# A change to a kernel

A Trainium2 kernel in raw Bass. Each change is traced through the code before it is run; then its result is given, and at the end why.

## The inputs

From the reference program:

~~~python
D_MODEL = 1024
BATCH = 1
SEQ = 128
DEPTH = 2
DEC_BATCH = 1
DEC_SEQ = 256
PAST_LEN = 128
GRID_W = 64
N_MIXERS = 2
N_HYENA_LAYERS = (DEPTH + 1) // 2
N_ATTN_LAYERS = DEPTH // 2
SHORT_CONV = 3
FILTER_HIDDEN = 64
N_BANDS = 16
POS_EMB_DIM = 1 + 2 * N_BANDS
DECAY_TARGET = 1e-2
FAST_DECAY_PCT = 0.3
SLOW_DECAY_PCT = 1.5
N_HEADS = 16
HEAD_DIM = D_MODEL // N_HEADS
WIN_ROWS = 8
WIN_COLS = 16
Q_BLOCK = 128
N_GROUPS = 4
EXPERTS_PER_GROUP = 4
N_EXPERTS = N_GROUPS * EXPERTS_PER_GROUP
TOP_K = 2
D_EXPERT = 512
DEEPNORM_ALPHA = (2 * DEPTH) ** 0.25
DEEPNORM_BETA = (8 * DEPTH) ** -0.25
LN_EPS = 1e-5
kernel_name = 'hybrid_hyena_natten_hmoe_diffusion_step'
~~~

The reference program's inputs, by name, type and shape:

~~~text
x_prompt: float32 [1, 128, 1024]
x_sample: float32 [1, 256, 1024]
cache_k: float32 [1, 1, 16, 128, 64]
cache_v: float32 [1, 1, 16, 128, 64]
c: float32 [1, 1024]
c_ctx: float32 [1024]
w_ada: float32 [2, 1024, 6144]
b_ada: float32 [2, 6144]
ln_g: float32 [2, 2, 1024]
ln_b: float32 [2, 2, 1024]
hy_w_in: float32 [1, 1024, 3072]
hy_b_in: float32 [1, 3072]
hy_conv_w: float32 [1, 3, 3072]
hy_conv_b: float32 [1, 3072]
hy_f_w1: float32 [1, 33, 64]
hy_f_b1: float32 [1, 64]
hy_f_w2: float32 [1, 64, 64]
hy_f_b2: float32 [1, 64]
hy_f_w3: float32 [1, 64, 2048]
hy_f_freq: float32 [1, 64]
hy_decay: float32 [1, 2048]
hy_d: float32 [1, 1024]
hy_w_out: float32 [1, 1024, 1024]
hy_b_out: float32 [1, 1024]
na_w_qkv: float32 [1, 1024, 3072]
na_b_qkv: float32 [1, 3072]
na_rpb: float32 [1, 16, 15, 31]
na_w_out: float32 [1, 1024, 1024]
na_b_out: float32 [1, 1024]
moe_w_group: float32 [2, 1024, 4]
moe_b_group: float32 [2, 4]
moe_w_expert: float32 [2, 1024, 16]
moe_b_expert: float32 [2, 16]
moe_w_up: float32 [2, 16, 1024, 1024]
moe_w_down: float32 [2, 16, 512, 1024]
~~~

## The kernel

This version passes the check below. Parts that the changes do not touch are left out, as marked.

~~~python
import itertools
import math
from contextlib import ExitStack
import numpy as np
import concourse.bass as bass
from concourse import mybir
D = 1024
KT = D // 128
PROMPT, SAMPLE = 128, 256
TOK = PROMPT + SAMPLE
TT = TOK // 128
COND = [0, 1, 1]
DEPTH = 2
HEADS, DH = 16, 64
# ... lines 15 to 19 left out
SLOT_TOK = 32
MAX_NB = TOK // SLOT_TOK
MAX_BLOCKS = 2 * TOK // SLOT_TOK + EXPERTS
FH, FEAT = 64, 33
ALPHA = (2 * DEPTH) ** 0.25
LN_EPS = 1e-5
PAD = TOK + 3
SEQ_AT = [(0, PROMPT, 1), (PROMPT, TOK, PROMPT + 2)]
TILE_AT = [1, PROMPT + 2, PROMPT + 2 + 128]
NEG = -1.0e30
RING = 6
EXTRA = 5
ADA_W, IN_W, OUT_W, QKV_W = 12, 6, 2, 6
MOE_W = 3 * EXPERTS
COND_SEG = [("cond0", 0, 0), ("cond1", 0, 1), ("cond2", 0, 2), ("cond3", 0, 3), ("cond4", 0, 11),
            ("cond5", 1, 0), ("cond6", 1, 1), ("cond7", 1, 2), ("cond8", 1, 3)]
DOTS = [[4, 5, 6, 7, 8, 9, 10], [4, 5, 6, 7, 8, 9, 10, 11]]
# ... lines 37 to 44 stand in the diff
def place_weights():
    free, held, last, loads = list(range(RING)), [], {}, {}
    for name in LOAD_ORDER:
        n = PIECES.get(name, 1)
        W_AT[name] = len(W_SLOT)
        if name.startswith("moe"):
            turn = free + [RING + 1, RING + 2, RING, RING + 3, RING + 4]
            slots = [turn[s % len(turn)] for s in range(MOE_W)]
            free = [s for s in slots[-len(turn):] if s < RING]
        else:
            slots = []
            for _ in range(n):
                slots.append(free.pop(0))
                (held if name.startswith("sb") else free).append(slots[-1])
            if name in LAST_DOTS:
                free.append(held.pop())
        for slot in slots:
            loads[slot] = loads.get(slot, 0) + 1
            W_SLOT.append(slot)
            W_COUNT.append(loads[slot])
            W_PREV.append(last.get(slot))
            last[slot] = len(W_SLOT) - 1
place_weights()
def ending(l):
    return [(f"out{l}_00", 1), (f"out{l}_01", 1), (f"out{l}_10", 1), (f"xf{l}_0", 2), (f"out{l}_11", 1), (f"logit{l}_0", 1), (f"tok{l}_0", 2),
            (f"out{l}_20", 1), (f"xf{l}_1", 2), (f"out{l}_21", 1), (f"logit{l}_1", 1), (f"tok{l}_1", 2),
            (f"gf{l}", 1), (f"xf{l}_2", 2), (f"logit{l}_2", 1), (f"tok{l}_2", 2), (f"rank{l}", 1)]
G_AT = {}
_at = 0
for _name, _n in [("mlp0", 1), ("decay0", 1), ("decay1", 1), ("mlp1", 1), ("decay2", 1), ("decay3", 1),
                  ("cond0", 1), ("filt0", 4), ("cond0_sum", 1), ("cond1", 1), ("filt1", 4), ("cond1_sum", 1),
                  ("cond2", 1), ("filt2", 4), ("cond2_sum", 1), ("cond3", 1), ("cond3_sum", 1), ("xm0", 8),
                  *[p for s in range(IN_W) for p in ((f"in_{s}", 4), *([(f"filtK{q}", 4) for q in range(3)] if s == 0 else []))
                    if s < 5],
# ... lines 79 to 85 stand in the diff
def bank_of(g):
    if g in APART:
        return APART[g]
    shift = 0
    for first, fixed, bank in (("out0_00", "xf0_2", 4), ("xm1_0", "xm1_0", 0), ("out1_00", "xf1_2", 4)):
        if g >= G_AT[first]:
            shift = bank - G_AT[fixed] % 8
    return (g + shift) % 8
V_ADA, V_CC, V_CS, V_BQK = 0, 96, 104, 112
V_BIN, V_CW, V_CB = 128, 152, 224
V_LNG, V_LNB = 248, 280
V_COLS = 312
MLP_W1, MLP_W2, MLP_COL = TOK, TOK + FH, TOK + 3 * FH
MLP_COLS = MLP_COL + 3
DFT_COLS = 2560
MC_TRI, MC_ONES, MC_PREF = 0, 128, 256
# ... lines 102 to 144 left out
def side_by_side(A, feat, cols):
# ... lines 146 to 152 left out
    for half in range(2):
        mlp[0:FH, MLP_W2 + half * FH:MLP_W2 + (half + 1) * FH] = A["hy_f_w2"][0]
# ... lines 155 to 171 left out
def build(nc, A, y_prompt, y_sample, new_k, new_v):
# ... lines 173 to 177 left out
    with ctx:
# ... lines 179 to 181 left out
        RA = RING * 16384
        RX0 = RA + 12288 + 12384
        RTOK = RX0 + 12384
        RK = RTOK + 12288
        RM = RK + 24576
# ... lines 187 to 190 left out
        hT = at("hT", [128, KT, TOK], RA)
# ... lines 192 to 210 left out
        tok = at("tok", [128, TT, D], RTOK)
# ... lines 212 to 237 left out
        bv = at("bv", [128, D], RM + 8192)
# ... lines 239 to 303 left out
        ps = [ctx.enter_context(nc.psum_tensor(f"bank{i}", [128, 512], f32)) for i in range(8)]
# ... lines 305 to 308 left out
        group_ready = sem("group_ready")
        evacuated = [sem(f"evacuated{b}") for b in range(8)]
        first_in, x_in, filt_in, rows_in, rows_moe_in, moe_in, att_in, dft_in = (
            sem(n) for n in ("first_in", "x_in", "filt_in", "rows_in", "rows_moe_in", "moe_in", "att_in", "dft_in"))
# ... lines 313 to 351 left out
        def bank_spans(t):
            if t < 2:
                return [(bank_at(t, o), slice(256 * o, 256 * o + 256)) for o in range(4)]
            return [(ps[6 + h][:, :], slice(512 * h, 512 * h + 512)) for h in range(2)]
        def w_view(i, k, n):
            return ring[W_SLOT[i]][:, :].rearrange("p (k n) -> p k n", k=k)
        def cond_rows(l):
            return ring[W_SLOT[W_AT[f"sb{l}"]]]
        def wait_weights(eng, i):
            eng.wait_ge(w_loaded[W_SLOT[i]], 16 * W_COUNT[i])
        def wait_group(eng, g):
            eng.wait_ge(group_ready, g + 1)
        def wait_evacuated(eng, g):
            eng.wait_ge(evacuated[g % 8], g // 8 + 1)
# ... lines 366 to 369 left out
        def _(sp):
            def last_group(j):
                for seg, _, _ in COND_SEG:
                    if j == W_AT[seg]:
                        return G_AT[seg]
                for l in range(DEPTH):
                    if 0 <= j - W_AT[f"out{l}"] < OUT_W:
                        return G_AT[f"out{l}_2{j - W_AT[f'out{l}']}"]
                for s in range(IN_W):
                    if j == W_AT[f"in_{s}"]:
                        return G_AT[f"in_{s}"] + 3
                for s in range(QKV_W):
                    if j == W_AT[f"qkv_{s}"]:
                        return G_AT["qk"] + 4 * s + 3 if s < 4 else G_AT["v"] + TT * (s - 4) + TT - 1
            def wait_slot_free(i):
# ... lines 385 to 387 left out
                for l in range(DEPTH):
                    m = W_AT[f"moe{l}"]
# ... lines 390 to 392 left out
                    if j == W_AT[f"sb{l}"]:
                        sp.wait_ge(dot_done, len(DOTS[0]) + l * len(DOTS[1]))
                        return
                    for r, n in enumerate(DOTS[l]):
                        if j == W_AT[f"dot{l}_{n}"]:
                            sp.wait_ge(dot_done, l * len(DOTS[0]) + r + 1)
                            return
                sp.wait_ge(group_ready, last_group(j) + 1)
            def load(i, src, k):
                wait_slot_free(i)
                sp.dma_start(w_view(i, k, 4096 // k), src.rearrange("(k p) n -> p k n", p=128)
# ... lines 404 to 411 left out
            def experts(l):
                up, down = A["moe_w_up"][l], A["moe_w_down"][l]
                first = W_AT[f"moe{l}"]
                def piece(i, src):
                    sp.dma_start(w_view(i, 4, 1024), src.rearrange("o (k p) n -> p (o k) n", p=128)
                                 ).then_inc(w_loaded[W_SLOT[i]], 16)
                S = moe_sems[l]
                def wait_used(i):
                    e, c = divmod(i, 3)
# ... lines 421 to 425 left out
                for i in range(MOE_W):
                    e, c = divmod(i, 3)
# ... lines 428 to 431 left out
                    if e < FIRST:
                        who = slice(e, e + 1)
# ... lines 434 to 440 left out
                    elif i == RING or i == RING + 1:
                        sp.wait_ge(group_ready, G_AT[f"out{l}_21"] + 1)
                        if l == 1:
                            sp.wait_ge(kv_out, 32)
                    elif i == RING + 2:
                        sp.wait_ge(group_ready, G_AT[f"tok{l}_2"] + 2)
# ... lines 447 to 459 left out
            def cond(k):
                seg, l, n = COND_SEG[k]
                load(W_AT[seg], A["w_ada"][l][:, n * 512:(n + 1) * 512], 8)
            def load_named(name):
# ... lines 464 to 466 left out
                elif name == "in_0":
                    i = W_AT[name]
                    wait_slot_free(i)
                    for b, landed in enumerate((in0_half, w_loaded[W_SLOT[i]])):
                        sp.dma_start(w_view(i, 8, 512)[:, 4 * b:4 * b + 4, :],
                                     A["hy_w_in"][0][512 * b:512 * b + 512, 0:512].rearrange("(k p) n -> p k n", p=128)).then_inc(landed, 16)
                elif kind == "in":
                    load(W_AT[name], A["hy_w_in"][0][:, int(n) * 512:(int(n) + 1) * 512], 8)
                elif kind == "qkv":
                    load(W_AT[name], A["na_w_qkv"][0][:, int(n) * 512:(int(n) + 1) * 512], 8)
                elif kind.startswith("dot"):
                    l = int(kind[3:])
                    r = 512 * (int(n) - DOTS[l][0])
                    load(W_AT[name], A[f"k_ada{l}"][r:r + 512, :], 4)
                else:
                    i = W_AT[name]
# ... lines 483 to 487 left out
            sp.dma_start(dabs[0:1, :], bass.AP(A["hy_decay"].tensor, A["hy_decay"].offset, [[0, 1], [1, 2 * D]])).then_inc(dabs_in, 16)
            for d in range(2):
                sp.dma_start(fw3[d * FH:(d + 1) * FH, :], A["hy_f_w3"][0][:, d * D:(d + 1) * D]).then_inc(filt_in, 16)
            cond(0)
            cond(1)
            cond(2)
            cond(3)
            sp.dma_start(x[:, 0, :], A["x_prompt"][0]).then_inc(x_in, 16)
            sp.dma_start(x[:, 1:3, :], A["x_sample"][0].rearrange("(t p) d -> p t d", p=128)).then_inc(x_in, 16)
            for name in LOAD_ORDER[LOAD_ORDER.index("in_0"):LOAD_ORDER.index("out0")]:
                load_named(name)
                if name == "in_0":
                    sp.dma_start(dft[:], A["k_dft"]).then_inc(dft_in, 16)
                    sp.wait_ge(group_ready, G_AT["decay3"] + 1)
                    sp.dma_start(skip[:], bass.AP(A["hy_d"].tensor, A["hy_d"].offset, [[0, 128], [1, D]])).then_inc(dft_in, 16)
            for s in range(OUT_W):
# ... lines 504 to 510 stand in the diff
                load(W_AT["out1"] + s, A["na_w_out"][0][:, s * 512:(s + 1) * 512], 8)
            experts(1)
            rows_after_experts(1)
            for h in range(2):
                hs = slice(h * 512, (h + 1) * 512)
                sp.wait_ge(ln_done, 3 * TT + 1 + h)
                sp.dma_start(y_sample[0, 128:256, hs], x[:, 2, hs]).then_inc(y_out, 16)
            for h in range(2):
                hs = slice(h * 512, (h + 1) * 512)
                sp.wait_ge(prompt_done, h + 1)
                sp.dma_start(y_prompt[0, :, hs], x[:, 0, hs]).then_inc(y_out, 16)
            for h in range(2):
                hs = slice(h * 512, (h + 1) * 512)
                sp.wait_ge(ln_done, 3 * TT + 3 + h)
                sp.dma_start(y_sample[0, 0:128, hs], x[:, 1, hs]).then_inc(y_out, 16)
            sp.wait_ge(y_out, 96)
        @block.gpsimd
        def _(pool):
            def row_to_all(dst, src, n):
                return pool.dma_start(dst, bass.AP(src.tensor, src.offset, [[0, 128], [1, n]]))
            for n in range(6):
                t, h = divmod(n, 2)
# ... lines 533 to 539 left out
            for n in range(6):
                h, q = divmod(n, 3)
                hs = slice(h * 512, (h + 1) * 512)
                for r in range(2 if n < 5 else 1):
                    pool.wait_ge(tmp_ready, 2 * n + r + 1)
                    nc.gpsimd.tensor_tensor(Y[:, q, r, hs], Y[:, q, r, hs], ytmp[n % 2][:, r, :], (ALU.subtract, ALU.add)[r]
# ... lines 546 to 551 left out
            def moe_side(l):
# ... lines 553 to 563 left out
                for t in range(TT):
                    for h in range(2):
                        wait_evacuated(pool, G_AT[f"tok{l}_{t}"] + h)
                    pool.dma_start(token_rows[l][512 * t:512 * t + 512, :].rearrange("(p j) n -> p (j n)", j=4), tok[:, t, :]
# ... lines 568 to 595 left out
                load_group(1, slice(1, 2), 1)
                load_group(2, slice(2, 3), 0)
                pool.wait_ge(nb_ready, l + 1)
                pool.wait_ge(evacuated[G_AT[f"gf{l}"] % 8], G_AT[f"gf{l}"] // 8 + 1)
# ... lines 600 to 609 left out
            pool.wait_ge(group_ready, G_AT["inv"] + KT)
# ... lines 611 to 613 left out
            pool.dma_start(kctxT[:], A["cache_kT"].rearrange("(k p) t -> p k t", p=128)).then_inc(att_in, 16)
            pool.dma_start(vctx[:].rearrange("t (h d) -> t h d", d=DH),
                           A["cache_v"][0, 0].rearrange("h t d -> t h d")).then_inc(att_in, 16)
            row_to_all(bv[:], A["na_b_qkv"][:, 2 * D:3 * D], D).then_inc(att_in, 16)
# ... lines 618 to 630 left out
            for h in range(2):
                hs = slice(h * 512, (h + 1) * 512)
                pool.wait_ge(norm_done, 2 * TT * 3 + h + 1)
                nc.gpsimd.tensor_tensor(x[:, 0, hs], x[:, 0, hs], rows_moe[:, 1, hs], ALU.mult).then_inc(prompt_scaled, 1)
                pool.wait_ge(prompt_scaled, h + 1)
                nc.gpsimd.tensor_tensor(x[:, 0, hs], x[:, 0, hs], rows_moe[:, 2, hs], ALU.add).then_inc(prompt_done, 1)
        @block.tensor
        def _(pe):
            def bank(g):
                if g >= 8:
                    wait_evacuated(pe, g - 8)
                return ps[bank_of(g)]
            def mm(out, lhsT, rhs, first=True, last=True):
                return nc.tensor.matmul(out, lhsT, rhs, start=first, stop=last)
            def cond_rows_of(k):
                name, l, n0 = COND_SEG[k]
                i = W_AT[name]
                out = bank(G_AT[name])
                wait_weights(pe, i)
                w = w_view(i, 8, 512)
                for j in range(KT):
                    q = slice(32 * (j % 4), 32 * (j % 4) + 32)
                    last = mm(out[q, :], scond[:, j, :], w[:, j, :], j < 4, j >= 4)
                last.then_inc(group_ready, 1)
            def cond_sum_of(k):
                name, l, n0 = COND_SEG[k]
                out = bank(G_AT[f"{name}_sum"])
                wait_evacuated(pe, G_AT[name])
                for f in range(4):
                    last = mm(out[:, 2 * f:2 * f + 2], arow_at[l][:, n0 % 2, f * 128:(f + 1) * 128], cond_sum[:])
                last.then_inc(group_ready, 1)
            def gates(name, l, first_col, conds=(0, 1)):
                for c in conds:
                    for h in range(2):
                        g = G_AT[name] + 2 * (c - conds[0]) + h
                        out = bank(g)
                        for j in range(4):
                            col = mod[l][:, first_col + 4 * h + j, c:c + 1]
                            last = mm(out[:, j * 128:(j + 1) * 128], col.to_broadcast([128, 128]), ident[:])
                        last.then_inc(group_ready, 1)
            def transpose_tiles(name, src, count):
                for j in range(count):
                    out = bank(G_AT[name] + j)
                    for t in range(TT):
                        last = nc.tensor.transpose(out[:, t * 128:(t + 1) * 128], src[:, t, j * 128:(j + 1) * 128], ident[:])
                    last.then_inc(group_ready, 1)
            def turn_tile(name, src, t):
                for h in range(2):
                    out = bank(G_AT[name] + h)
                    for j in range(4):
                        last = nc.tensor.transpose(out[:, j * 128:(j + 1) * 128], src(4 * h + j, t), ident[:])
                    last.then_inc(group_ready, 1)
            def x_block(j, t):
                return x[:, t, j * 128:(j + 1) * 128]
            def to_tokens(name, src):
                for t in range(TT):
                    for h in range(2):
                        out = bank(G_AT[name] + 2 * t + h)
                        for j in range(4):
                            last = nc.tensor.transpose(out[:, j * 128:(j + 1) * 128], src(4 * h + j, t), ident[:])
                        last.then_inc(group_ready, 1)
            pe.wait_ge(mlp_in, 16)
            mm(bank(G_AT["mlp0"])[0:FH, 0:TOK], fw1, feat).then_inc(group_ready, 1)
            pe.wait_ge(row_ready, 1)
            pe.wait_ge(ones_ready, 1)
            def spread_decay(c):
                mm(bank(G_AT[f"decay{c}"])[:, :], ones[:], dabs[0:1, 512 * c:512 * c + 512]).then_inc(group_ready, 1)
            def filter_taps(t):
                for h in range(2):
                    for d in range(2):
                        f = slice(d * FH, (d + 1) * FH)
                        mm(bank(G_AT[f"filt{t}"] + 2 * h + d)[:, :], mh2[f, t * 128:(t + 1) * 128],
                           fw3[f, h * 512:(h + 1) * 512]).then_inc(group_ready, 1)
# ... lines 704 to 706 left out
            mm(bank(G_AT["mlp1"])[:, 0:TOK], fw2, mh1[:]).then_inc(group_ready, 1)
# ... lines 708 to 725 left out
            def spectrum_into(out, q, h, cos_src, sin_src):
                cs = slice(h * 512, (h + 1) * 512)
                for r, src in enumerate((cos_src, sin_src)):
                    if q == 0:
                        last = mm(out[r][:, :], (Cp, Sp)[r], src[:, 0, cs])
                    else:
                        for k in range(2):
                            last = mm(out[r][:, :], (Cs, Ss)[r][:, k, (q - 1) * 128:q * 128], src[:, 1 + k, cs],
                                      k == 0, k == 1)
                    last.then_inc(group_ready, 1)
            pe.wait_ge(x_in, 32)
            transpose_tiles("xm0", x, KT)
            for s in range(IN_W):
                i = W_AT[f"in_{s}"]
                w = w_view(i, 8, 512)
                if s == 0:
                    pe.wait_ge(in0_half, 16)
                    for k in range(KT):
# ... lines 744 to 746 left out
                        for f in range(4):
                            last = mm(bank(G_AT["in_0"] + f)[:, 0:TOK], w[:, k, f * 128:(f + 1) * 128], hT0[:, k, :], k == 0, k == KT - 1)
                            if k == KT - 1:
                                last.then_inc(group_ready, 1)
                else:
                    wait_weights(pe, i)
                for f in range(4 if s > 0 else 0):
                    out = bank(G_AT[f"in_{s}"] + f)
                    for k in range(KT):
                        last = mm(out[:, 0:TOK], w[:, k, f * 128:(f + 1) * 128], hT0[:, k, :], k == 0, k == KT - 1)
                    last.then_inc(group_ready, 1)
                if s == 0:
                    pe.wait_ge(dft_in, 32)
                    for q in range(3):
                        for h in range(2):
                            out = [bank(G_AT[f"filtK{q}"] + 2 * h + r) for r in range(2)]
# ... lines 763 to 773 left out
            for n in range(6):
                out = [bank(G_AT[f"dft{n}"] + r) for r in range(2)]
                spectrum_into(out, n % 3, n // 3, tok, tok)
            cond_sum_of(6)
            for j in range(KT):
# ... lines 779 to 783 left out
                out = bank(G_AT["inv"] + j)
                js = slice(j * 128, (j + 1) * 128)
                mm(out[:, 0:128], Y[:, 0, 0, js], Cpi, True, False)
                mm(out[:, 0:128], Y[:, 0, 1, js], Spi, False, True)
                n = 0
                for q in range(2):
                    for r in range(2):
                        last = mm(out[:, 128:TOK], Y[:, 1 + q, r, js], (Ci, Si)[r][:, q, :], n == 0, n == 3)
                        n += 1
                last.then_inc(group_ready, 1)
# ... lines 794 to 796 left out
            def project_out(l, src):
                def half(t, h):
                    i = W_AT[f"out{l}"] + h
                    wait_weights(pe, i)
                    w = w_view(i, 8, 512)
                    out = bank(G_AT[f"out{l}_{t}{h}"])
                    for k in range(KT):
                        last = mm(out[:, :], src[:, k, t * 128:(t + 1) * 128], w[:, k, :], k == 0, k == KT - 1)
                    last.then_inc(group_ready, 1)
                def turn(t):
                    for h in range(2):
                        out = bank(G_AT[f"xf{l}_{t}"] + h)
# ... lines 809 to 811 left out
                        last.then_inc(group_ready, 1)
                def logits(t):
                    out = bank(G_AT[f"logit{l}_{t}"])
                    for h in range(2):
                        wait_evacuated(pe, G_AT[f"xf{l}_{t}"] + h)
                        for k in range(4 * h, 4 * h + 4):
                            last = mm(out[:, 0:20], hT[:, k, t * 128:(t + 1) * 128], wr[:, k, :], k == 0, k == KT - 1)
                    last.then_inc(group_ready, 1)
                def rows_of(t):
                    turn_tile(f"tok{l}_{t}", lambda j, t: hT[:, j, t * 128:(t + 1) * 128], t)
                half(0, 0)
                half(0, 1)
                half(1, 0)
                turn(0)
                half(1, 1)
# ... lines 827 to 829 left out
                half(2, 0)
                turn(1)
                half(2, 1)
                logits(1)
                rows_of(1)
                out = bank(G_AT[f"gf{l}"])
                pe.wait_ge(mod_ready, (3, 5)[l])
                for c in range(2):
                    for h in range(2):
                        for o in range(4):
                            col = mod[l][:, 40 + 2 * o + h, c:c + 1]
                            last = mm(out[32 * o:32 * o + 32, 256 * c + 128 * h:256 * c + 128 * h + 128],
                                      col.to_broadcast([128, 32]), ident[:])
                last.then_inc(group_ready, 1)
# ... lines 844 to 846 left out
            def moe(l):
                S = moe_sems[l]
                def add_x(strips):
                    for o in strips:
                        mm(ps[2 + o][:, :].rearrange("p (t n) -> p t n", t=2), eye_alpha[:], x[:, 0:2, 256 * o:256 * o + 256], True, False)
                wait_evacuated(pe, G_AT[f"tok{l}_1"] + 1)
# ... lines 853 to 859 left out
                out = bank(G_AT[f"rank{l}"])
                tri, ones = mc[:, MC_TRI:MC_TRI + 128], mc[:, MC_ONES:MC_ONES + 128]
                mm(out[:, 0:64], tri, Msel[:].rearrange("p t e -> p (t e)"), True, False)
                for u in range(TT):
                    last = mm(out[:, 16 * u + 16:64].rearrange("p (t e) -> p t e", e=16), ones,
                              Msel[:, u:u + 1, :].to_broadcast([128, TT - u, 16]), False, u == TT - 1)
                last.then_inc(group_ready, 1)
                wait_evacuated(pe, G_AT[f"logit{l}_2"])
                for h in range(2):
                    wait_evacuated(pe, G_AT[f"tok{l}_2"] + h)
                pe.wait_ge(wk_ready, l + 1)
                for k in range(2):
                    for t in range(TT):
                        last = mm(ps[6 + k][:, t * 128:(t + 1) * 128], wk[:, k, t:t + 1].to_broadcast([128, 128]), ident[:])
                last.then_inc(spread_ready, 1)
                wait_all_evacuated(pe, G_AT[f"rank{l}"] + 1)
                first = W_AT[f"moe{l}"]
                def combine(done, end=False):
                    for r in range(TT):
                        if r == 2:
                            pe.wait_ge(S["combined"], done)
                        for o in range(4):
                            t = ((2, 0, 1), (0, 1, 2))[o % 2][r]
                            last = mm(bank_at(t, o), ohT[32 * o:32 * o + 32, t, :], yg[32 * o:32 * o + 32, COND[t], :], False,
# ... lines 884 to 889 left out
                def expert(e, nb, base):
# ... lines 891 to 894 left out
                    wup = [w_view(i0 + c, 4, 1024) for c in range(2)]
                    wd = w_view(i0 + 2, 4, 1024)
                    groups = (0, nb) if e < EXPERTS - 1 else (0, whole_pairs(base + nb) - base)
                    with pe.Fori(*groups) as b:
                        w1 = base + b + 1
                        pe.wait_ge(S["xgT_ready"], w1)
                        for k in range(KT):
# ... lines 902 to 904 left out
                            for q in range(4):
                                last = mm(ps[0][32 * q:32 * q + 32, 0:256].rearrange("s (g n) -> s g n", n=32),
# ... lines 907 to 914 left out
                        for q in range(4):
                            for o in range(4):
                                last = mm(ps[1][32 * o:32 * o + 32, 0:256], heT[:, 32 * q:32 * q + 32],
                                          wd[:, q, 256 * o:256 * o + 256], q == 0, q == 3)
                        last.then_inc(S["y_ready"], 1)
                    mm(ps[0][0:2, 0:2], ident[:, 0:2], ident[:, 0:2]).then_inc(expert_done[l], 1)
                    return nb_next
                pe.wait_ge(S["oh_ready"], 1)
                for t in range(TT):
                    for j in range(4):
                        last = mm(ps[1][32 * j:32 * j + 32, 0:256], hot[:, t, :], tok[:, t, 256 * j:256 * j + 256], t == 0, t == TT - 1)
# ... lines 926 to 929 left out
                for k in range(2):
                    for t in range(TT):
                        last = mm(ps[6 + k][:, t * 128:(t + 1) * 128], idxf[:, k, t:t + 1].to_broadcast([128, 128]), ident[:])
# ... lines 933 to 937 left out
                for n in range(2 * TT):
                    for j in range(4):
                        last = mm(ps[1][32 * j:32 * j + 32, 256:256 + LIST], oh2[:, n // TT, n % TT, :], in_group[:, n, :],
# ... lines 941 to 944 left out
                for h in range(2):
                    last = mm(ps[6 + h][:, :], eye_alpha[:], x[:, 2, 512 * h:512 * h + 512], True, False)
# ... lines 947 to 953 left out
                    nb, total = nb_next, nb + total
                total = whole_pairs(total)
                pe.wait_ge(S["ohT_ready"], total + 1)
                pe.wait_ge(S["yg_ready"], total * 2 + 2)
                combine(total * 2 + 1, True).then_inc(acc_ready, 1)
            project_out(0, yT)
            moe(0)
            cond_rows_of(7)
            cond_rows_of(8)
            cond_sum_of(7)
            cond_sum_of(8)
            for k in (7, 8):
                wait_evacuated(pe, G_AT[f"cond{k}_sum"])
            pe.wait_ge(norm_done, 2 * TT + 2)
            turn_tile("xm1_0", x_block, 0)
            pe.wait_ge(norm_done, 2 * TT + 4)
# ... lines 970 to 978 stand in the diff
                w = w_view(i, 8, 512)
                for f in range(4):
# ... lines 981 to 995 stand in the diff
                for j in range(4):
                    last = nc.tensor.transpose(out[:, j * 128:(j + 1) * 128], kT[:, 4 * h + j, 0:128], ident[:])
                last.then_inc(group_ready, 1)
            pe.wait_ge(mod_ready, 5)
            gates("gm1a", 1, 16, (0,))
            gates("gm1b", 1, 16, (1,))
            wait_all_evacuated(pe, G_AT["out1_00"])
            pe.wait_ge(att_in, 48)
            units = TT * PAIRS
            def scores(u):
                t, j = divmod(u, PAIRS)
                if u >= 2:
                    pe.wait_ge(p_ready if u - 2 < PAIRS else max_ready, 2 * (u - 1))
                S = [ps[2 * (u % 2) + i] for i in range(2)]
                d = [slice(DH * i, DH * i + DH) for i in range(2)]
                q = [qT[d[i], j, t * 128:(t + 1) * 128] for i in range(2)]
                if t == 0:
                    for i in range(2):
                        last = mm(S[i][:, 0:PROMPT], q[i], kT[d[i], j, 0:PROMPT])
                else:
                    for i in range(2):
                        mm(S[i][:, 0:SAMPLE], q[i], kT[d[i], j, PROMPT:TOK])
                    for i in range(2):
                        last = mm(S[i][:, SAMPLE:SAMPLE + PAST], q[i], kctxT[d[i], j, :])
                last.then_inc(s_ready, 1)
            def flip(u):
# ... lines 1022 to 1026 left out
                for i in range(2):
                    for c in range(1 if u < PAIRS else 3):
                        cs = slice(c * 128, (c + 1) * 128)
                        last = nc.tensor.transpose(ps[4 + i][:, cs], P[:, u % 3, i, cs], ident[:])
                last.then_inc(t_ready, 1)
            def weigh(u):
                t, j = divmod(u, PAIRS)
# ... lines 1034 to 1038 left out
                values = [tok[:, 0, :]] if t == 0 else [tok[:, 1, :], tok[:, 2, :], vctx[:, :]]
                for c, val in enumerate(values):
                    for i in range(2):
                        hs = slice((2 * j + i) * DH, (2 * j + i + 1) * DH)
                        last = mm(ps[6 + quad % 2][DH * i:DH * i + DH, (u % 4) * 128:(u % 4 + 1) * 128], val[:, hs],
# ... lines 1044 to 1056 left out
        def _(act):
# ... lines 1058 to 1061 left out
            def cond_rows_copied(k):
# ... lines 1063 to 1065 left out
                nc.scalar.activation(arow_at[l][:, n0 % 2, :], ps[bank_of(g)][:, :], ACT.Copy).then_inc(evacuated[g % 8], 1)
            def cond_sum_copied(k):
# ... lines 1068 to 1070 left out
                nc.scalar.activation(mod[l][:, 4 * n0:4 * n0 + 4, :].rearrange("p f c -> p (f c)"), ps[bank_of(g)][:, 0:8],
                                     ACT.Copy).then_inc(evacuated[g % 8], 1)
# ... lines 1073 to 1091 left out
            def condition_rows(l):
                wait_weights(act, W_AT[f"sb{l}"])
                both = cond_rows(l)[:, 0:2 * D]
                nc.scalar.activation(both, both, ACT.Silu).then_inc(sb_ready, 1)
            def spectrum_sin(q):
                for h in range(2):
                    g = G_AT[f"filtK{q}"] + 2 * h + 1
                    wait_group(act, g)
                    nc.scalar.activation(K[:, q, 1, h * 512:(h + 1) * 512], ps[bank_of(g)][:, :], ACT.Copy).then_inc(evacuated[g % 8], 1)
            def modulate_odd(name, l, shift, scale, dst=hT):
                for j in range(1, KT, 2):
                    g = G_AT[name] + j
                    wait_group(act, g)
                    for c, (a, b) in enumerate(((0, PROMPT), (PROMPT, TOK))):
                        last = nc.scalar.activation(dst[:, j, a:b], ps[bank_of(g)][:, a:b], ACT.Identity,
                                                    bias=mod[l][:, shift + j, c:c + 1], scale=mod[l][:, scale + j, c:c + 1])
                    last.then_inc(evacuated[g % 8], 1)
# ... lines 1109 to 1122 left out
            for n in range(24):
# ... lines 1124 to 1127 left out
                for a, b, at_ in SEQ_AT:
                    last = nc.scalar.activation(zt[:, n % 2, at_:at_ + b - a], ps[bank_of(g)][:, a:b], ACT.Identity,
                                                bias=VT[:, V_BIN + n:V_BIN + n + 1])
                last.then_inc(evacuated[g % 8], 1)
# ... lines 1132 to 1144 left out
            for n in range(6):
                g = G_AT["ut"] + n
                wait_group(act, g)
                nc.scalar.activation(tok[:, n // 2, (n % 2) * 512:(n % 2 + 1) * 512], ps[bank_of(g)][:, :], ACT.Copy
                                     ).then_inc(evacuated[g % 8], 1)
# ... lines 1150 to 1158 left out
            def center_tile(n, t):
                act.wait_ge(mean_ready, TT * n + t + 1)
                spans = [(x[:, t, hs], hs) for hs in (slice(0, 512), slice(512, 1024))] if n % 2 == 0 else bank_spans(t)
# ... lines 1162 to 1165 left out
            def modulate_upper(name, l, shift, scale, t):
# ... lines 1167 to 1169 left out
                for j in range(4):
                    last = nc.scalar.activation(hT[:, 4 + j, t * 128:(t + 1) * 128], ps[bank_of(g)][:, j * 128:(j + 1) * 128], ACT.Identity,
                                                bias=mod[l][:, shift + 4 + j, c:c + 1], scale=mod[l][:, scale + 4 + j, c:c + 1])
                last.then_inc(evacuated[g % 8], 1)
            def rows_of(l, t):
                for h in range(2):
                    g = G_AT[f"tok{l}_{t}"] + h
                    wait_group(act, g)
                    nc.scalar.activation(tok[:, t, :].rearrange("a (j m p) -> a m j p", j=4, m=KT)[:, 4 * h:4 * h + 4, :, :],
                                         ps[bank_of(g)][:, :].rearrange("a (m j p) -> a m j p", m=4, j=4), ACT.Copy
                                         ).then_inc(evacuated[g % 8], 1)
            def moe(l):
# ... lines 1182 to 1191 left out
                nc.scalar.activation(gate_s[:].rearrange("p c n -> p (c n)"), ps[bank_of(g)][:, :], ACT.Copy).then_inc(evacuated[g % 8], 1)
# ... lines 1193 to 1236 left out
                if l == 0:
                    act.wait_ge(mod_ready, 4)
                    modulate_upper("xm1_1", 1, 0, 8, 1)
                    modulate_upper("xm1_2", 1, 0, 8, 2)
# ... lines 1241 to 1247 left out
            for j in range(KT):
                g = G_AT["qk"] + KT + j
                wait_group(act, g)
                nc.scalar.activation(kT[:, j, :], ps[bank_of(g)][:, 0:TOK], ACT.Identity,
                                     bias=VT[:, V_BQK + KT + j:V_BQK + KT + j + 1]).then_inc(evacuated[g % 8], 1)
            for g in (G_AT["v"], G_AT["v"] + TT):
                wait_evacuated(act, g)
            act.dma_start(new_v[0, 0].rearrange("h t d -> t h d"), tok[:, 0, :].rearrange("t (h d) -> t h d", d=DH)
                          ).then_inc(kv_out, 16)
            for h in range(2):
                g = G_AT["kctx"] + h
                wait_group(act, g)
                nc.scalar.activation(kst[:, h * 512:(h + 1) * 512], ps[bank_of(g)][:, :], ACT.Copy).then_inc(evacuated[g % 8], 1)
            for h in range(2):
                wait_evacuated(act, G_AT["kctx"] + h)
# ... lines 1263 to 1265 left out
            def exponentials(u):
                for i in range(2):
                    m = slice(2 * u + i, 2 * u + i + 1)
# ... lines 1269 to 1293 left out
        def _(dve):
# ... lines 1295 to 1321 left out
            def dot_row(l, r):
                p, q = divmod(r, 4)
                n = DOTS[l][p]
                i = W_AT[f"dot{l}_{n}"]
# ... lines 1326 to 1330 left out
                for c in range(2):
                    ins = v.tensor_tensor_reduce(scratch, w_view(i, 4, D)[:, q, :], cond_rows(l)[:, c * D:(c + 1) * D], 1.0, 0.0,
# ... lines 1333 to 1347 left out
            for n in range(2):
                g = G_AT[f"mlp{n}"]
                wait_group(dve, g)
                p = slice(0, FH * (n + 1))
                arg, rnd = marg[p, :], mrnd[p, :]
                v.tensor_scalar(arg, ps[bank_of(g)][p, 0:TOK], fcol[p, n:n + 1], fcol[p, 2:3], ALU.add, ALU.mult
                                ).then_inc(evacuated[g % 8], 1)
# ... lines 1355 to 1360 left out
                for c in (2 * n, 2 * n + 1):
                    g = G_AT[f"decay{c}"]
                    wait_group(dve, g)
                    v.tensor_copy(dabs[:, 512 * c:512 * c + 512], ps[bank_of(g)][:, :]).then_inc(evacuated[g % 8], 1)
            for t in range(TT):
                dve.wait_ge(decay_ready, t + 1)
                for h in range(2):
                    n = 2 * t + h
                    hs = slice(h * 512, (h + 1) * 512)
# ... lines 1370 to 1372 left out
                    for d in range(2):
                        wait_group(dve, g + d)
                        v.tensor_tensor(ftmp[n % 2][:, d, :], ps[bank_of(g + d)][:, :],
                                        decay[:, t, d * D + h * 512:d * D + (h + 1) * 512], ALU.mult
                                        ).then_inc(evacuated[(g + d) % 8], 1)
# ... lines 1378 to 1380 left out
                    link(v.scalar_tensor_tensor(out=hsum[:, t, hs], in0=ftmp[n % 2][:, 1, :], scalar=cols[:, 3 + t:4 + t],
# ... lines 1382 to 1384 left out
            def spectrum_cos(q):
                dve.wait_ge(dft_in, 32)
                for h in range(2):
                    g = G_AT[f"filtK{q}"] + 2 * h
                    hs = slice(h * 512, (h + 1) * 512)
                    wait_group(dve, g)
                    v.tensor_tensor(K[:, q, 0, hs], ps[bank_of(g)][:, :], skip[:, hs], ALU.add).then_inc(evacuated[g % 8], 1)
            cond_done(0, 0, 16, G_AT["cond3_sum"] + 1)
            v.memset(credit[:, 3:4], 0.0).then_inc(mod_ready, 1)
            def gates(name):
                for n in range(4):
                    g = G_AT[name] + n
                    wait_group(dve, g)
                    v.tensor_copy(gate[:, n // 2, (n % 2) * 512:(n % 2 + 1) * 512], ps[bank_of(g)][:, :]).then_inc(evacuated[g % 8], 1)
            def modulate_even(name, l, shift, scale, dst=hT):
                for j in range(0, KT, 2):
                    g = G_AT[name] + j
                    wait_group(dve, g)
                    for c, (a, b) in enumerate(((0, PROMPT), (PROMPT, TOK))):
                        last = v.tensor_scalar(dst[:, j, a:b], ps[bank_of(g)][:, a:b], mod[l][:, scale + j, c:c + 1],
                                               mod[l][:, shift + j, c:c + 1], ALU.mult, ALU.add)
                    last.then_inc(evacuated[g % 8], 1)
# ... lines 1407 to 1410 left out
            for n in range(24):
                g = G_AT[f"in_{n // 4}"] + n % 4
                part, j = divmod(n, KT)
# ... lines 1414 to 1432 left out
            for n in range(6):
                h, q = divmod(n, 3)
                hs = slice(h * 512, (h + 1) * 512)
# ... lines 1436 to 1441 left out
                link(v.tensor_tensor(Y[:, q, 0, hs], uc[:, :], K[:, q, 0, hs], ALU.mult))
                v.tensor_tensor(ytmp[n % 2][:, 0, :], us[:, :], K[:, q, 1, hs], ALU.mult).then_inc(tmp_ready, 1)
                v.tensor_tensor(Y[:, q, 1, hs], uc[:, :], K[:, q, 1, hs], ALU.mult).then_inc(evacuated[gc % 8], 1)
                dve.wait_ge(evacuated[gc % 8], gc // 8 + 1)
                v.tensor_tensor(ytmp[n % 2][:, 1, :], us[:, :], K[:, q, 0, hs], ALU.mult).then_inc(evacuated[(gc + 1) % 8], 1)
                wait_evacuated(dve, gc + 1)
                v.memset(credit[:, 5:6], 0.0).then_inc(tmp_ready, 1)
                if n == 5:
                    v.tensor_tensor(Y[:, q, 1, hs], Y[:, q, 1, hs], ytmp[n % 2][:, 1, :], ALU.add).then_inc(Y_ready, 1)
# ... lines 1451 to 1453 left out
            for j in range(KT):
                g = G_AT["inv"] + j
                wait_group(dve, g)
                for a, b, at_ in SEQ_AT:
                    last = v.tensor_tensor(yT[:, j, a:b], ps[bank_of(g)][:, a:b], x0T[:, j, at_:at_ + b - a], ALU.mult)
                last.then_inc(evacuated[g % 8], 1)
# ... lines 1460 to 1477 left out
            def modulate_lower(name, l, shift, scale, t, half=0):
                g = G_AT[name] + half
                wait_group(dve, g)
                c = COND[t]
                for j in range(4):
                    f = 4 * half + j
                    last = v.tensor_scalar(hT[:, f, t * 128:(t + 1) * 128], ps[bank_of(g)][:, j * 128:(j + 1) * 128],
                                           mod[l][:, scale + f, c:c + 1], mod[l][:, shift + f, c:c + 1], ALU.mult, ALU.add)
                last.then_inc(evacuated[g % 8], 1)
            def add_logits(l, t):
# ... lines 1488 to 1490 left out
                ins = v.tensor_tensor(Lg[:, t, :], ps[bank_of(g)][:, 0:20], br[:], ALU.add)
                ins.then_inc(evacuated[g % 8], 1)
                dve.wait_ge(evacuated[g % 8], g // 8 + 1)
            def residual(l):
# ... lines 1495 to 1497 left out
                for name, n in (("gm0", 4),) if l == 0 else (("gm1a", 2), ("gm1b", 2)):
# ... lines 1499 to 1505 left out
                def add_projection(t):
                    for h in range(OUT_W):
                        g = G_AT[f"out{l}_{t}{h}"]
                        hs = slice(h * 512, (h + 1) * 512)
                        wait_group(dve, g)
                        v.tensor_tensor(tmp[:, h, :], ps[bank_of(g)][:, :], gate[:, COND[t], hs], ALU.mult).then_inc(evacuated[g % 8], 1)
                        wait_evacuated(dve, g)
                        link(v.tensor_tensor(x[:, t, hs], x[:, t, hs], tmp[:, h, :], ALU.add))
                        link(v.bn_stats(st[:, t, h, :], x[:, t, hs]))
                    spread_of(2 * l, t, 2)
                    center(2 * l, t)
                for t in range(TT):
# ... lines 1518 to 1520 left out
                    modulate_lower(f"xf{l}_{t}", l, 24, 32, t)
# ... lines 1522 to 1534 left out
            def moe(l):
# ... lines 1536 to 1567 left out
                rk, cnt = ps[bank_of(g)][:, 0:48].rearrange("p (t e) -> p t e", t=TT), ps[bank_of(g)][:, 48:64]
# ... lines 1569 to 1574 left out
                v.scalar_tensor_tensor(out=pos[:], in0=nbase[:, 16:32].unsqueeze(1).to_broadcast([128, TT, 16]),
                                       scalar=float(SLOT_TOK), in1=rk, op0=ALU.mult, op1=ALU.add).then_inc(evacuated[g % 8], 1)
# ... lines 1577 to 1664 left out
                    v.tensor_tensor(yg[:, c, :], ysb[:], gate_s[:, c, :], ALU.mult).then_inc(S["yg_ready"], 1)
                dve.wait_ge(acc_ready, l + 1)
                for t in range(TT):
                    spans = bank_spans(t)
                    for i, (src, _) in enumerate(spans):
                        link(v.bn_stats(st[:, t, i, :], src))
                    spread_of(2 * l + 1, t, len(spans))
                    if t == 1:
                        center(2 * l + 1, 0)
                        center(2 * l + 1, 1)
                if l == 0:
                    cond_done(1, 0, 16, G_AT["cond8_sum"] + 1)
                    v.memset(credit[:, 4:5], 0.0).then_inc(mod_ready, 1)
                    center(2 * l + 1, 2)
            residual(0)
            moe(0)
# ... lines 1681 to 1692 stand in the diff
                v.tensor_scalar(qT[:, j, :], ps[bank_of(g)][:, 0:TOK], VT[:, V_BQK + j:V_BQK + j + 1], DH ** -0.5,
                                ALU.add, ALU.mult).then_inc(evacuated[g % 8], 1)
                for r in (2 * j, 2 * j + 1):
                    dot_row(1, r)
            for r in range(2 * KT, DOT_ROWS[1]):
# ... lines 1698 to 1710 stand in the diff
                    wait_group(dve, g)
                    v.tensor_copy(gate[:, c, h * 512:(h + 1) * 512], ps[bank_of(g)][:, :]).then_inc(evacuated[g % 8], 1)
            units = TT * PAIRS
            def maximum(u):
                dve.wait_ge(s_ready, u + 1)
                for i in range(2):
                    S, m = ps[2 * (u % 2) + i], nmax[:, 2 * u + i:2 * u + i + 1]
                    if u < PAIRS:
                        ins = v.reduce_max(m, S[:, 0:PROMPT], AX, negate=True)
                    else:
                        if i == 0:
                            dve.wait_ge(t_ready, u - 2)
                            dve.wait_ge(bias_in[(u - PAIRS) % 3], 16 * ((u - PAIRS) // 3 + 1))
                            dve.wait_ge(pad_ready, 1)
                        ins = v.tensor_tensor_reduce(P[:, u % 3, i, :], S[:, 0:384], bm[:, (u - PAIRS) % 3, i, :], -1.0, 3.0e38,
                                                     ALU.add, ALU.min, m)
# ... lines 1727 to 1739 left out
            def heads_out(w):
                t, half = divmod(w, 2)
                dve.wait_ge(pv_done, 4 * w + 4)
                v.tensor_copy(qT[:, 4 * half:4 * half + 4, t * 128:(t + 1) * 128],
# ... lines 1744 to 1757 left out
            for src, hs in bank_spans(2):
                link(v.scalar_tensor_tensor(out=x[:, 2, hs], in0=src, scalar=mv[:, 2, 0:1], in1=rows_moe[:, 1, hs],
# ... lines 1760 to 1762 left out
            for h in range(2):
                hs = slice(h * 512, (h + 1) * 512)
                v.scalar_tensor_tensor(out=x[:, 2, hs], in0=x[:, 2, hs], scalar=sd[:, 0, 2:3], in1=rows_moe[:, 2, hs],
                                       op0=ALU.mult, op1=ALU.add).then_inc(ln_done, 1)
            for h in range(2):
                hs = slice(h * 512, (h + 1) * 512)
                dve.wait_ge(norm_done, 2 * TT * 3 + 2 + h + 1)
                link(v.tensor_tensor(x[:, 1, hs], x[:, 1, hs], rows_moe[:, 1, hs], ALU.mult))
                v.tensor_tensor(x[:, 1, hs], x[:, 1, hs], rows_moe[:, 2, hs], ALU.add).then_inc(ln_done, 1)
# ... lines 1772 to 1796 left out
~~~

## The check

Each version is built for the chip and then run in the instruction-level simulator with its race detector on. The run must end, and the outputs must be finite and agree with the reference within bounds. A version can fail by a data race, a semaphore race, a deadlock, NaN or inf, wrong values, a read of memory that it has not written, or a refusal by the build. The simulator fills memory that was never written with NaN and refuses most reads of bytes that still belong to an earlier tile.

## Change 1, to the kernel above

~~~diff
--- before.py
+++ after.py
@@ -37,8 +37,8 @@
 DOT_ROWS = [4 * len(pieces) for pieces in DOTS]
 LOAD_ORDER = ["cond0", "cond1", "cond2", "cond3", "in_0", "sb0", "dot0_4", "in_1", "dot0_5", "dot0_6", "in_2", "dot0_7", "in_3", "dot0_8",
               "in_4", "dot0_9", "cond4", "in_5", "dot0_10", "cond5", "cond6", "out0", "moe0", "cond7", "cond8",
-              "sb1", "qkv_0", "dot1_4", "dot1_5", "qkv_1", "dot1_6", "dot1_7", "qkv_2", "dot1_8", "dot1_9", "qkv_3", "dot1_10", "dot1_11",
-              "qkv_4", "qkv_5", "out1", "moe1"]
+              "qkv_4", "qkv_5", "sb1", "qkv_0", "dot1_4", "dot1_5", "qkv_1", "dot1_6", "dot1_7", "qkv_2", "dot1_8", "dot1_9", "qkv_3",
+              "dot1_10", "dot1_11", "out1", "moe1"]
 LAST_DOTS = [f"dot{l}_{DOTS[l][-1]}" for l in range(DEPTH)]
 PIECES = {"out0": OUT_W, "out1": OUT_W, "moe0": MOE_W, "moe1": MOE_W}
 W_AT, W_SLOT, W_COUNT, W_PREV = {}, [], [], []
@@ -79,7 +79,7 @@
                   ("cond4", 1), ("in_5", 4), ("cond4_sum", 1), ("cond5", 1),
                   ("ut", 6), ("cond5_sum", 1), ("cond6", 1), *[(f"dft{n}", 2) for n in range(6)], ("cond6_sum", 1),
                   ("inv", 8), ("gm0", 4), *ending(0),
-                  ("cond7", 1), ("cond8", 1), ("cond7_sum", 1), ("cond8_sum", 1), ("xm1_0", 2), ("xm1_1", 2), ("xm1_2", 2), ("qk", 16), ("v", 6), ("kctx", 2), ("gm1a", 2), ("gm1b", 2), *ending(1)]:
+                  ("cond7", 1), ("cond8", 1), ("cond7_sum", 1), ("cond8_sum", 1), ("xm1_0", 2), ("xm1_1", 2), ("xm1_2", 2), ("v", 6), ("qk", 16), ("kctx", 2), ("gm1a", 2), ("gm1b", 2), *ending(1)]:
     G_AT[_name] = _at
     _at += _n
 APART = {G_AT[f"cond{k}{part}"]: k - 7 for k in (7, 8) for part in ("", "_sum")}
@@ -504,7 +504,7 @@
                 load(W_AT["out0"] + s, A["hy_w_out"][0][:, s * 512:(s + 1) * 512], 8)
             experts(0)
             for name in LOAD_ORDER[LOAD_ORDER.index("cond7"):LOAD_ORDER.index("out1")]:
-                if name == "qkv_1":
+                if name == "dot1_4":
                     rows_after_experts(0)
                 load_named(name)
             for s in range(OUT_W):
@@ -970,9 +970,17 @@
             turn_tile("xm1_1", x_block, 1)
             pe.wait_ge(norm_done, 2 * TT + 6)
             turn_tile("xm1_2", x_block, 2)
-            for t in range(TT):
-                for h in range(2):
-                    wait_evacuated(pe, G_AT[f"xm1_{t}"] + h)
+            for h in range(2):
+                i = W_AT[f"qkv_{4 + h}"]
+                wait_weights(pe, i)
+                w = w_view(i, 8, 512)
+                for t in range(TT):
+                    for half in range(2):
+                        wait_evacuated(pe, G_AT[f"xm1_{t}"] + half)
+                    out = bank(G_AT["v"] + TT * h + t)
+                    for k in range(KT):
+                        last = mm(out[:, :], hT[:, k, t * 128:(t + 1) * 128], w[:, k, :], k == 0, k == KT - 1)
+                    last.then_inc(group_ready, 1)
             for s in range(4):
                 i = W_AT[f"qkv_{s}"]
                 wait_weights(pe, i)
@@ -981,15 +989,6 @@
                     out = bank(G_AT["qk"] + 4 * s + f)
                     for k in range(KT):
                         last = mm(out[:, 0:TOK], w[:, k, f * 128:(f + 1) * 128], hT[:, k, :], k == 0, k == KT - 1)
-                    last.then_inc(group_ready, 1)
-            for h in range(2):
-                i = W_AT[f"qkv_{4 + h}"]
-                wait_weights(pe, i)
-                w = w_view(i, 8, 512)
-                for t in range(TT):
-                    out = bank(G_AT["v"] + TT * h + t)
-                    for k in range(KT):
-                        last = mm(out[:, :], hT[:, k, t * 128:(t + 1) * 128], w[:, k, :], k == 0, k == KT - 1)
                     last.then_inc(group_ready, 1)
             for h in range(2):
                 out = bank(G_AT["kctx"] + h)
@@ -1681,12 +1680,20 @@
             modulate_lower("xm1_0", 1, 0, 8, 0)
             modulate_lower("xm1_0", 1, 0, 8, 0, 1)
             modulate_lower("xm1_1", 1, 0, 8, 1)
-            modulate_lower("xm1_2", 1, 0, 8, 2)
             dve.wait_ge(rows_moe_in, 32)
             for t in range(TT):
+                if t == 1:
+                    modulate_lower("xm1_2", 1, 0, 8, 2)
                 wait_group(dve, G_AT[f"xm1_{t}"] + 1)
                 affine_g(t, rows_moe)
                 affine_b(t, rows_moe[:, 2, :])
+            dve.wait_ge(att_in, 48)
+            for n in range(6):
+                g = G_AT["v"] + n
+                h, t = divmod(n, TT)
+                hs = slice(h * 512, (h + 1) * 512)
+                wait_group(dve, g)
+                v.tensor_tensor(tok[:, t, hs], ps[bank_of(g)][:, :], bv[:, hs], ALU.add).then_inc(evacuated[g % 8], 1)
             for j in range(KT):
                 g = G_AT["qk"] + j
                 wait_group(dve, g)
@@ -1698,13 +1705,6 @@
                 dot_row(1, r)
             cond_done(1, 16, 48, None)
             v.memset(credit[:, 4:5], 0.0).then_inc(mod_ready, 1)
-            dve.wait_ge(att_in, 48)
-            for n in range(6):
-                g = G_AT["v"] + n
-                h, t = divmod(n, TT)
-                hs = slice(h * 512, (h + 1) * 512)
-                wait_group(dve, g)
-                v.tensor_tensor(tok[:, t, hs], ps[bank_of(g)][:, :], bv[:, hs], ALU.add).then_inc(evacuated[g % 8], 1)
             for c, name in enumerate(("gm1a", "gm1b")):
                 for h in range(2):
                     g = G_AT[name] + h
~~~

### Trace

**Step 1. The hunks.**
- LOAD_ORDER: qkv_4 and qkv_5 move before sb1. This alters W_AT, W_SLOT, W_COUNT and W_PREV through `place_weights`.
- Group list: ("v", 6) moves before ("qk", 16). G_AT of both changes, and the banks and `evacuated` indices of qk.
- SP: `rows_after_experts(0)` moves from before qkv_1 to before dot1_4.
- PE: the wait for all six xm1 groups is replaced by per-tile waits inside a V loop placed before Q/K. The old V loop, between qk and kctx, goes.
- DVE: `modulate_lower("xm1_2", ...)` moves into the affine loop at t == 1.
- DVE: `dve.wait_ge(att_in, 48)` and the six V evacuations into tok move before the Q evacuations and dot rows.

**Step 2. Ring slots.** Before moe0 six slots are free, so `turn` has 11 entries. Pieces 37..47 leave free = t4, t5, t0, t1, t2, t3.
- After: cond7 t4, cond8 t5, qkv_4 t0, qkv_5 t1, sb1 t2 (held), qkv_0 t3. Then dot1_4 t4, dot1_5 t5, qkv_1 t0 (after qkv_4), dot1_6 t1 (after qkv_5), dot1_7 t3 (after qkv_0), qkv_2 t4, dot1_8 t5, dot1_9 t0 (after qkv_1), qkv_3 t1, dot1_10 t3, dot1_11 t4 (after qkv_2).
- Before, `rows_after_experts(0)` followed exactly six loads, all in slots last held by moe pieces. It does so now too: dot1_4 is the first load to wait on cond7. Its inherited waits are therefore the same kind.

**Step 3. Can SP, PE and DVE wait in a circle?**
- qkv_1 waits for `G_AT["v"] + TT * (s - 4) + TT - 1` with s = 4, i.e. v+2, whose weights are qkv_4. dot1_6 waits for v+5. Both come before qk on PE.
- DVE needs rows_moe_in before V. Those rows are issued after qkv_0, which waits only on moe pieces among printed dependencies.
- Q groups 0..3 pair with rows 0..7 (dot1_4, dot1_5); groups 4..7 pair with rows 8..15 (dot1_6, dot1_7). dot1_7 needs qk+3, dot1_9 needs qk+7, and dot1_11 needs qk+11, whose bank needs qk+3 evacuated. Each lies earlier than its consumer. No printed cycle appears.
- The Pool lines just before the kctxT load (611 to 613) are left out, so whether att_in can reach 48 this early is not visible.

**Step 4. V's inputs and banks.** Put xm1_0 at X, bank 0. Then v = X+6..X+11 (banks 6, 7, 0..3), qk = X+12..X+27 (bank 4 through bank 3), kctx = X+28, X+29 (banks 4, 5).
- Banks 6 and 7 held tile 2's accumulator. PE has passed `pe.wait_ge(norm_done, 2 * TT + 6)` before V, as the first qk groups had before.
- V tile t reads hT columns of tile t after `wait_evacuated(pe, G_AT[f"xm1_{t}"] + half)` for both halves. By the end of h = 0 all tiles are covered, so qk reading all of hT is covered too.
- PE emits v+3h+t in count order, then qk, so `group_ready` numbering matches.

**Step 5. The DVE move of xm1_2.** The evacuation waits for its group through `wait_group`. `affine_g(0)` writes x tile 0, after waiting for xm1_0+1. The later tiles still wait for their own transposes. PE's v+2 needs xm1_2, which DVE reaches after tile 0's affine; nothing printed there depends on v+2.

**Step 6. V into tok and the dot rows.** ACT still waits for v and v+TT, the two halves of token tile 0, before the new_v DMA. The definition of `scratch` in `dot_row` is left out. Whether it shares bytes with tok, which would now matter, cannot be settled here.

**Step 7. Waits that went with the removed V block.** The old block called `bank(G_AT["v"] + n)`, and `bank(g)` does `wait_evacuated(pe, g - 8)`. With old v = qk+16, these calls waited for qk+8 .. qk+13. Old kctx = qk+22 and qk+23 then waited for qk+14 and qk+15. Those eight groups are exactly K's: ACT runs `g = G_AT["qk"] + KT + j` and writes `kT[:, j, :]`, incrementing `evacuated[g % 8]`. So the implicit bank waits ordered every kT write before the kctx reads, save that the first kctx group reads only j 0..3, already covered.

**Step 8. The kctx waits now.** kctx = qk+16 and qk+17.
- h = 0: `bank(G_AT["kctx"] + 0)` waits for the evacuation of qk+8, kT[0] only. Then `nc.tensor.transpose(out[:, ...], kT[:, 4 * h + j, 0:128], ident[:])` reads j = 0, 1, 2, 3. kT[1], kT[2] and kT[3] come from qk+9, qk+10, qk+11, with no PE wait on them.
- h = 1: the bank wait covers qk+9, kT[1]. The reads are kT[4..7], from qk+12..qk+15. None is covered.

Does another line close this? The diff's context shows `out = bank(G_AT["kctx"] + h)` and the next printed line, 996, is `for j in range(4):`; no line is left out between. Banks for qk+8..qk+15 waited on qk+0..qk+7, which DVE evacuates into qT. DVE waits for no later K evacuation in printed lines between them. The SP loads that gate qkv_3 wait on dot_done and group_ready, which show PE or DVE progress and not ACT's writes.

**Step 9. Is it real overlap?** For h = 1 the last K group, qk+15, is finished by PE only two groups before its kT is read. ACT can start that activation only after `group_ready` counts qk+15, while PE proceeds to kctx. The Trainium skill's architecture overview says the engines run in parallel and are ordered only through semaphores. Thus ACT's write of kT[7] and PE's read of kT[7] have no edge between them; kT[2..6] likewise. The later `wait_all_evacuated(pe, G_AT["out1_00"])` comes after the transposes and protects only the scores.

**Step 10. Weighing.** The kT race follows from printed lines and exists on every schedule. Stale kT bytes reaching new_k would be its numerical result, but the race detector should report the unordered pair first. The hidden Pool wait and `scratch` are possibilities only. The forecast is a data race on kT between ACT's K evacuation and PE's kctx transposes.

Verdict before the run: it fails with a data race (chance of passing: 4 in 100).

### Result

The version failed with a data race.

~~~text
RaceCondition: Single-core race (core 0)
READ(kT_70) without proper synchronization with prior op WRITE(kT_70) which is Activation instruction #243, but this READ is only synchronized with Activation instructions through #242.
Prior Instruction I-7766 : ACT Activation wait:S[group_ready]>=155 out=[dt.float32@kT_70_set+384:[[3072, 128], [1, 384]]] in=[dt.float32@bank5_set:[[512, 128], [1, 384]], dt.float32@first_157_set+121:[[448, 128], [1, 1]], 1, 0] func=ActivationFunctionType.Identity  update:S[evacuated2]++1
Current Instruction I-4806 :  PE Matmult out=[dt.float32@bank4_set+128:[[512, 128], [1, 128]]] in=[dt.float32@first_157_set+312:[[448, 128], [1, 128]], dt.float32@kT_70_set+384:[[3072, 128], [1, 128]]] start_tensor_calc=True stop_tensor_calc=True is_transpose=True tile_size=(128, 128) tile_position=(0, 0) 
~~~

## Trying a fix

Step 8 of the trace found it: `WRITE(kT_70)` at column 384 is kT[1] of qk+9 (`evacuated2`), and the PE transpose into `bank4_set+128` is kctx h = 0, j = 1. The repair must make PE wait for every K evacuation that each half reads.

~~~diff
--- before.py
+++ after.py
@@ -994,4 +994,6 @@
                 out = bank(G_AT["kctx"] + h)
                 for j in range(4):
+                    wait_evacuated(pe, G_AT["qk"] + KT + 4 * h + j)
+                for j in range(4):
                     last = nc.tensor.transpose(out[:, j * 128:(j + 1) * 128], kT[:, 4 * h + j, 0:128], ident[:])
                 last.then_inc(group_ready, 1)
~~~

Each half now waits for its four kT writes. ACT's K loop needs only groups that PE has already issued, so no circle forms. The next increment of each counter belongs to a group whose `bank` call PE makes later, so the counts hold. PE reached kctx, so att_in did reach 48 and the early V block ran. What remains is later code: the last dot rows, out1 and moe1 in new slots, and the unseen `scratch`. Chance of passing: 85 in 100.

The patched version passed the check.

The run confirms that the added `wait_evacuated` calls cure the race; the patched version was not run on a chip. The early V block stays. Given up is overlap inside each half: its first transpose now waits for all four K evacuations. The forecast's "whose `bank` call PE makes later" is false for qk+8: the next increment of its counter belongs to the first kctx group, whose `bank` call comes just before, though its transposes follow the wait. Its "out1 and moe1 in new slots" is too wide: the first piece of out1 takes t5 before and after the change, and moe1's pieces in the slots from `RING` up keep their slots.

## Why change 1 failed

The deciding rule is in the message: a read needs an edge from the write, and a wait for one Activation instruction does not cover the next. Before the change, V's six `bank` calls supplied the edges for qk+8 to qk+13, and kctx's own two, then numbered six higher relative to qk, those for qk+14 and qk+15, as a side effect of bank reuse.

A chip is exposed too: the Trainium skill's architecture overview calls unsynchronised access by parallel engines a real hazard, so PE may transpose stale kT.

The trace in hindsight. Steps 7 and 8 decided it and hold. Step 9 lists "kT[7]" and "kT[2..6] likewise", leaving out kT[1], the reported block, though step 8 had it. The slot and bank counts of steps 2 and 4 recount correctly.

Step 3 left the Pool wait before `att_in` open, step 6 the bytes of `scratch`. The patched version keeps the early V and the early `dve.wait_ge(att_in, 48)` and passes, so in the simulator neither brings a deadlock or a race. Step 5 rested on `affine_g`, and step 10's path to new_k on the kst store, both left out.

To carry over. When groups are moved, added or removed between a producer and a reader that are ordered only by PSUM bank reuse, recompute which group each `bank(g)` call now waits for (g - 8). Check that every SBUF block read afterwards is covered, by such a wait or by another edge, not just the first.
